# A change to a kernel

A Trainium2 kernel in Tile. Each change is traced through the code before it is run; then its result is given, and at the end why.

## The inputs

From the reference program:

~~~python
D_MODEL = 1024
BATCH = 1
SEQ = 512
DEPTH = 1
GRID_W = 64
CTX_LEN = 256
RWKV_HEADS = 8
RWKV_HEAD_DIM = 64
RWKV_WIDTH = RWKV_HEADS * RWKV_HEAD_DIM
DECAY_LORA = 64
ICLR_LORA = 64
GATE_LORA = 128
SGU_WIDTH = 512
SGU_GROUPS = 8
CHUNK = 128
N_EXPERTS = 32
TOP_K = 4
D_EXPERT = D_MODEL
SWIGLU_LIMIT = 7.0
SWIGLU_ALPHA = 1.702
ROW_BLOCK = 128
N_BRANCHES = 2
RMS_EPS = 1e-6
LN_EPS = 1e-5
GN_EPS = 64e-5
RWKV_SPLIT = (RWKV_WIDTH, RWKV_WIDTH, RWKV_WIDTH, DECAY_LORA, DECAY_LORA, ICLR_LORA, ICLR_LORA, GATE_LORA)
RWKV_COLS = 3 * RWKV_WIDTH + 2 * DECAY_LORA + 2 * ICLR_LORA + GATE_LORA
SGU_COLS = 2 * SGU_WIDTH
GATE_COLS = N_BRANCHES * D_MODEL
IN_COLS = RWKV_COLS + SGU_COLS + GATE_COLS
kernel_name = 'hybrid_rwkv7_chunksgu_moe_dit_layer'
_first_inputs = setup_inputs
_narrow_inputs = setup_inputs
~~~

The reference program's inputs, by name, type and shape:

~~~text
x: float32 [1, 512, 1024]
c: float32 [1, 1024]
ctx: float32 [1, 256, 1024]
c_ctx: float32 [1024]
w_ada: float32 [1, 1024, 6144]
b_ada: float32 [1, 6144]
norm1_g: float32 [1, 1024]
w_in: float32 [1, 1024, 4992]
shift_mu: float32 [1, 1920]
decay_w0: float32 [1, 2, 512]
decay_lora_b: float32 [1, 2, 64, 512]
iclr_a0: float32 [1, 2, 512]
iclr_lora_b: float32 [1, 2, 64, 512]
gate_lora_b: float32 [1, 128, 512]
k_k: float32 [1, 512]
k_a: float32 [1, 512]
r_k: float32 [1, 8, 64]
gn_w: float32 [1, 512]
gn_b: float32 [1, 512]
w_out_rwkv: float32 [1, 512, 1024]
sgu_ln_w: float32 [1, 512]
sgu_ln_b: float32 [1, 512]
sgu_w_spatial: float32 [1, 8, 128, 128]
sgu_b_spatial: float32 [1, 8, 128]
w_out_sgu: float32 [1, 512, 1024]
w_o: float32 [1, 1024, 1024]
norm2_g: float32 [1, 1024]
router_w: float32 [1, 1024, 32]
router_b: float32 [1, 32]
exp_w_gate: float32 [1, 32, 1024, 1024]
exp_b_gate: float32 [1, 32, 1024]
exp_w_up: float32 [1, 32, 1024, 1024]
exp_b_up: float32 [1, 32, 1024]
exp_w_down: float32 [1, 32, 1024, 1024]
exp_b_down: float32 [1, 32, 1024]
final_norm_g: float32 [1024]
~~~

## The kernel

This version passes the check below. Parts that the changes do not touch are left out, as marked.

~~~python
import math
from contextlib import ExitStack
import concourse.bass as bass
import concourse.tile as tile
from concourse import mybir
F32 = mybir.dt.float32
F32R = mybir.dt.float32r
BF = mybir.dt.bfloat16
I32 = mybir.dt.int32
U32 = mybir.dt.uint32
AF = mybir.ActivationFunctionType
OP = mybir.AluOpType
PSUM = bass.MemoryType.PSUM
DRAM = bass.MemoryType.DRAM
D = 1024
NCTX = 256
NLAT = 512
NT = NCTX + NLAT
NE = 32
ES = math.exp(-0.5)
FILLA = [2, 1, 1] * 16
UNIT = 6
NS0 = 8
TPOOL = 2
RAW = 6
# ... lines 26 to 32 stand in the diff
PRE, PRE1 = (5, 9, 12), (12, 13, 14)
S_END, S_AB, S_SUB, NSUB, S_BON = 14, 14, 17, 4, 16
C_TRI = 0
C_MSK = C_TRI + 260
C_MSKC = C_MSK + 256
C_BLK = C_MSKC + 64
C_HS = C_BLK + 128
C_M01 = C_HS + 160
C_TRIS = C_M01 + 2
NEARLY = C_TRIS + 128
C_IOTA = 0
# ... lines 44 to 50 stand in the diff
V_KK = V_MU + 15
V_KA = V_KK + 4
V_RK = V_KA + 4
V_GNW = V_RK + 4
V_GNB = V_GNW + 4
V_A0 = V_GNB + 4
NVEC = V_A0 + 8
def make_consts():
    import numpy as np
    c = np.zeros((128, NEARLY + NLATE), np.float32)
# ... lines 61 to 63 left out
    same = (p[:, None] // 64 == p[None, :] // 64)
# ... lines 65 to 90 left out
    l = c[:, NEARLY:]
    l[:, C_IOTA:C_IOTA + 128] = np.arange(128)
    l[:, C_IOTA1:C_IOTA1 + 128] = 1 + np.arange(128)
    c[:, C_TRIS:C_TRIS + 128] = p[:, None] < p[None, :]
    for i in range(4):
        l[:, C_TOK + 3 * i] = 128 * i
# ... lines 97 to 102 stand in the diff
            for j in range(0, 64, 32):
                hst[j + 2 * pr + h, 128 * pr + 64 * h:128 * pr + 64 * h + 64] = 1.0
    return c, hst, first
def layout(inp):
    import numpy as np
    g = {k: np.asarray(v) for k, v in inp.items()}
# ... lines 109 to 134 left out
    return bass.AP(tensor=ap1d.tensor, offset=ap1d.offset, ap=[[0, n]] + [list(x) for x in ap1d.ap])
class K:
    def __init__(self, tc, A, out):
        self.tc, self.nc, self.A, self.out = tc, tc.nc, A, out
# ... lines 139 to 141 left out
        mm(ps, aH, bH, start=first, stop=False)
        mm(ps, aL, bH, start=False, stop=False)
        return mm(ps, aH, bL, start=False, stop=last)
    def load(self, ap, shape, tag="raw", eng=None):
# ... lines 146 to 150 left out
    def split(self, raw, shape, pool_share=0.0):
        nc = self.nc
        n = shape[0] * shape[1]
        h = self.ring.tile([128, self.rn], F32R, name="wh")
        lo = self.ring.tile([128, self.rn], F32R, name="wl")
# ... lines 156 to 165 left out
    def consts(self):
        nc, A = self.nc, self.A
        cp = self.cpool
        self.late = cp.tile([128, NLATE], F32, name="late")
# ... lines 170 to 173 left out
        self.ident, self.sel2, self.selB, self.cls = first[:, 0:128], first[:, 128:130], first[0:44, 130:142], first[:, 142:148]
        self.eps = cp.tile([128, 6], F32, name="eps")
        for i, e in enumerate((1e-6, 1e-5, 64e-5, 1e-12, 7.0, 1.702 * 7.0)):
            nc.vector.memset(self.eps[:, i:i + 1], e)
    def ada_mm(self, n, ps):
        nc = self.nc
        nc.tensor.matmul(ps, self.sel4[:, n:n + 1].to_broadcast([44, 128]), self.bada, start=True, stop=False)
        for c in range(2):
            for h in range(2):
                raw = self.rB.tile([128, 1024], F32, name="raw").rearrange("p (a b) -> p a b", a=4)
                cs = slice(256 * c, 256 * c + 256)
# ... lines 185 to 213 left out
    def row_stats(self, x, pool, rs, n=1024):
        nc = self.nc
        junk = self.cH[:, 0:4, :].rearrange("p a b -> p (a b)")
        ss = pool.tile([128, 1], F32, name="ss")
        nc.scalar.activation(junk, x, AF.Square, accum_out=ss)
        sd = pool.tile([128, 1], F32, name="sd")
        nc.scalar.activation(sd, ss, AF.Sqrt, bias=self.eps[:, 0:1], scale=1.0 / n)
        nc.vector.reciprocal(rs, sd)
    def norm_in(self, tmp, x):
        nc = self.nc
        rs = tmp.tile([128, 1], F32, name="rs")
        self.row_stats(x, tmp, rs)
        nc.vector.tensor_scalar(x, x, rs, None, op0=OP.mult)
# ... lines 227 to 236 left out
        nc.scalar.activation(F, ps, AF.Copy, scale=mu(0))
# ... lines 238 to 247 left out
        nc.scalar.activation(F, ps, AF.Copy, scale=mu(0))
# ... lines 249 to 252 left out
        pl = self.ps.tile([128, 512], F32, name="acc")
        pc = self.ps.tile([128, 256], F32, name="b1") if ctx else None
# ... lines 255 to 265 left out
    def ada_row(self, j, tmp):
        nc = self.nc
        row = tmp.tile([1, 1024], F32, name="mrow", bufs=1)
        for h in range(2):
# ... lines 270 to 272 left out
            mH = tmp.tile([128, 512], F32R, name="mH", bufs=1)
# ... lines 274 to 277 left out
            pt = self.psK.tile([1, 512], F32, name="pt")
# ... lines 279 to 285 left out
    def start(self, pool, tmp, hcp):
        nc, A = self.nc, self.A
# ... lines 288 to 313 left out
        wa = [aload(2, 0, self.ring.tile([128, 2048], F32, name="wh").rearrange("p (a b) -> p a b", a=4))]
# ... lines 315 to 323 left out
        xT = tmp.tile([128, 8, NLAT], F32, name="xT", bufs=1)
# ... lines 325 to 351 left out
        ps = ada_tile("acc")
# ... lines 353 to 358 left out
        ps = ada_tile("acc")
# ... lines 360 to 368 left out
        H = self.ring.tile([128, 2048], F32R, name="wh").rearrange("p (a b) -> p a b", a=8)
        L = self.ring.tile([128, 2048], F32R, name="wl").rearrange("p (a b) -> p a b", a=8)
# ... lines 371 to 403 left out
        ps = ada_tile("acc")
# ... lines 405 to 412 left out
        ps = ada_tile("acc")
# ... lines 414 to 464 left out
    def proj_rwkv(self, pool, tmp):
        nc, A = self.nc, self.A
# ... lines 467 to 470 left out
        for dst, c0, m0, ctx in ((self.d_k, 512, 3, True), (self.d_v, 1024, 7, True), (self.d_r, 0, 11, False)):
            for c in range(2):
                raw = self.kraw if c0 == 512 and c == 0 else self.wload(w, 0, 8, c0 + 256 * c, 256)
# ... lines 474 to 530 left out
        nc, A = self.nc, self.A
# ... lines 532 to 546 left out
        self.P = {}
# ... lines 548 to 560 left out
        return bass.AP(tensor=x.tensor, offset=x.offset + t0, ap=[s[0], [t1 - t0, 2], [1, 256]])
    def pre_load(self, p):
        nc = self.nc
        W = self.W1
        G = self.P[p] = {}
        for n, src, bufs in (("k", self.d_k, 1), ("kk", self.d_kk, 1)):
# ... lines 567 to 570 left out
        cs = slice(128 * p, 128 * p + 128)
        A = self.A
# ... lines 573 to 582 left out
    def pre(self, p, sb):
        nc = self.nc
        W = self.W1
# ... lines 586 to 598 left out
        nc.scalar.activation(sg, sg, AF.Tanh, scale=0.5)
# ... lines 600 to 616 left out
        for d in range(2):
# ... lines 618 to 622 left out
            E = W.tile([128, 4, 65], F32, name="EIE")
# ... lines 624 to 685 left out
    def solve_sub(self, p, j0, j1):
# ... lines 687 to 689 left out
        if j0 == 0:
            M = G["M"] = W.tile([128, 32, 32], F32, name="Mu")
            T = G["T"] = W.tile([128, 32, 32], F32, name="Tu")
# ... lines 693 to 695 left out
        M, T = G["M"], G["T"]
# ... lines 697 to 702 left out
    def solve_join(self, p, half):
        nc = self.nc
        W = self.W1
        G = self.P[p]
        TT = self.TT[p % 2]
        if half == 0:
            T = G["T"]
# ... lines 710 to 734 left out
    def chain_prep(self, p, i):
        nc = self.nc
        W = self.W2
# ... lines 738 to 746 left out
        pt = self.psC.tile([128, 4, 128], F32, name="prep")
# ... lines 748 to 776 left out
    def chain(self, p, i):
        nc = self.nc
        W = self.W2
# ... lines 780 to 797 left out
        up = self.psC.tile([128, 2, 64], F32, name="ch", bufs=2)
# ... lines 799 to 836 left out
    def readout(self, p):
        nc = self.nc
        W = self.W2
# ... lines 840 to 844 left out
        ps = self.psR.tile([128, 512], F32, name="pre", bufs=2)
        nc.tensor.matmul(ps, blk, y, start=True, stop=True)
# ... lines 847 to 849 left out
        ps = self.psR.tile([128, 512], F32, name="pre", bufs=2)
        nc.tensor.matmul(ps, blk, sq, start=True, stop=True)
        nc.scalar.activation(sq, ps, AF.Sqrt, bias=self.eps[:, 2:3], scale=1.0 / 64)
# ... lines 853 to 891 left out
    def sgu(self, pool, tmp, step):
        nc, A = self.nc, self.A
        sb = A["sgu_b_spatial"]
        z = tmp.tile([128, 4, 512], F32, name="z")
        for c in range(4):
# ... lines 897 to 900 left out
            pt = self.ps.tile([128, 4, 128], F32, name="b1")
# ... lines 902 to 916 left out
        for i in range(4):
# ... lines 918 to 923 left out
            rs = tmp.tile([128, 1], F32, name="lrs", bufs=2)
# ... lines 925 to 937 left out
            ps = self.ps.tile([128, 4, 128], F32, name="acc")
# ... lines 939 to 957 left out
                ps = self.ps.tile([128, 512], F32, name="acc")
# ... lines 959 to 968 left out
        ps = self.psC.tile([128, 512], F32, name="fill")
# ... lines 970 to 980 left out
        nc.scalar.activation(g, ps, AF.Tanh, scale=0.5)
# ... lines 982 to 996 left out
    def merge_load(self, pool):
# ... lines 998 to 1004 left out
        for c in range(4):
            cs = slice(256 * c, 256 * c + 256)
# ... lines 1007 to 1020 left out
    def merge(self, keep):
        nc = self.nc
        self.mH = keep.tile([128, 8, 512], F32R, name="mH")
        acc = {}
        def part(o, k0, k1):
            if o not in acc:
                acc[o] = self.ps.tile([128, 512], F32, name="acc", bufs=6)
# ... lines 1028 to 1045 left out
    def wo_load(self, c):
        w = self.A["w_o"].rearrange("(k p) c -> p k c", p=128)
        cs = slice(256 * c, 256 * c + 256)
        H = self.mbW.tile([128, 8, 256], F32R, name="wh", bufs=4)
        L = self.mbW.tile([128, 8, 256], F32R, name="wh", bufs=4)
# ... lines 1051 to 1058 left out
    def project_out(self, c, H, L, tiles=range(4)):
        nc = self.nc
        cs = slice(256 * c, 256 * c + 256)
        for i in tiles:
            ps = self.ps.tile([128, 256], F32, name="acc", bufs=6)
# ... lines 1064 to 1071 left out
    def route_load(self, tmp, pool):
        nc, A = self.nc, self.A
# ... lines 1074 to 1081 left out
        self.oh = pool.tile([128, 4, 4, 32], F32, name="oh")
        self.mx = pool.tile([128, 4, 8], F32, name="mx")
        self.sel = tmp.tile([128, 4, 32], BF, name="sel")
        self.sums = tmp.tile([128, 3, 32], BF, name="sums")
# ... lines 1086 to 1088 left out
        self.tiles = {}
# ... lines 1090 to 1092 left out
        ps = self.ps.tile([128, 32], F32, name="acc", bufs=6)
# ... lines 1094 to 1096 left out
    def route_x(self, i, c0, c1):
        nc = self.nc
        tmp, g2 = self.rt[:2]
        if i not in self.tiles:
            self.tiles[i] = {"xg": tmp.tile([128, 1024], F32, name="xg", bufs=2), "ss": tmp.tile([128, 3], F32, name="ss", bufs=2), "n": 0}
        T = self.tiles[i]
        cs = slice(256 * c0, 256 * c1)
        x = self.xn[:, i, cs]
        nc.vector.tensor_mul(T["xg"][:, cs], x, g2[:, cs])
# ... lines 1106 to 1108 left out
    def route_T(self, i, c0, c1):
        nc = self.nc
        tmp, _, _, rw, _, _ = self.rt
        T = self.tiles[i]
# ... lines 1113 to 1115 left out
        pt = self.psN.tile([128, 4, 128], F32, name="b1")
# ... lines 1117 to 1119 left out
            nc.tensor.transpose(pt[:, j, :], T["xg"][:, 128 * k:128 * k + 128], self.ident)
# ... lines 1121 to 1124 left out
    def route_tile(self, i):
        nc = self.nc
        tmp, g2, sh2, rw, rb, _ = self.rt
        oh, sel = self.oh, self.sel
        iota = self.late[:, C_IOTA:C_IOTA + 128]
        T = self.tiles[i]
        ss, xg = T["ss"], T["xg"]
# ... lines 1132 to 1134 left out
        rs = tmp.tile([128, 1], F32, name="rs", bufs=2)
# ... lines 1136 to 1161 left out
    def route(self, tmp, pool):
        nc = self.nc
        oh, sel = self.oh, self.sel
        pp = self.ps.tile([128, 4, 32], F32, name="acc", bufs=6)
        with self.after(self.last_lg):
            nc.tensor.matmul(pp.rearrange("p a e -> p (a e)"), self.tri, sel.rearrange("p a e -> p (a e)"), start=True, stop=False)
            nc.tensor.matmul(pp[:, 1:].rearrange("p a e -> p (a e)"), self.ones, self.sums.rearrange("p a e -> p (a e)"), start=False, stop=True)
        self.pm1 = pool.tile([128, 4, 32], F32, name="pm1")
        nc.vector.scalar_tensor_tensor(self.pm1, pp, 1.0, sel, op0=OP.add, op1=OP.mult)
        self.pm = pool.tile([128, 4, 32], F32, name="pm")
        self.pos = pool.tile([128, 4, 32], F32, name="pos")
        nc.scalar.copy(self.pos, pp)
        self.tokb = pool.tile([128, 4, 3], BF, name="tokb")
        nc.vector.tensor_copy(self.tokb.rearrange("p a b -> p (a b)"), self.late[:, C_TOK:C_TOK + 12])
    def counts(self, pool):
        nc = self.nc
        nc.vector.tensor_scalar_add(self.pm, self.pm1, -1.0)
        pc = self.ps.tile([128, 32], F32, name="b1")
        ch = self.moe.tile([128, 4, 32], BF, name="ch")
        nc.vector.tensor_scalar(ch, self.pm, 0.0, None, op0=OP.is_ge)
        for j in range(4):
            nc.tensor.matmul(pc, self.ones, ch[:, j, :], start=(j == 0), stop=(j == 3))
        mc = self.moe.tile([128, 1], F32, name="mc")
        nc.vector.tensor_reduce(mc, pc, axis=mybir.AxisListType.X, op=OP.max)
        self.maxc = pool.tile([128, 1], I32, name="maxc")
        nc.vector.tensor_copy(self.maxc, mc)
    def scratch(self, *shape):
        t = self.mraw.tile([128, 2048], F32, name="raw", bufs=RAW)
# ... lines 1190 to 1209 stand in the diff
        dst = moe.tile([128, 4, 4], F32, name="dst")
# ... lines 1211 to 1274 stand in the diff
            nc.vector.tensor_copy(w[:, :, j, :], w[:, :, 0, :])
        yield
# ... lines 1277 to 1292 stand in the diff
            return self.fetched.pop((e, n))
        t = self.mraw.tile([128, 2048], F32, name="raw", bufs=RAW)
        v = t.rearrange("p (a b) -> p a b", a=2)
        if n < 8:
            k = 2 * (n % 4)
            src = A["exp_w_up" if n >= 4 else "exp_w_gate"][e].rearrange("(p k) f -> p k f", k=8)[:, k:k + 2, :]
# ... lines 1299 to 1303 left out
    def expert_prefetch(self):
        self.fetched = {}
        f = {(0, n): self.expert_raw(0, n) for n in range(RAW)}
        self.fetched = f
    def after(self, ins):
        from contextlib import nullcontext
# ... lines 1310 to 1312 left out
        h = self.mbW.tile([128, 2048], F32R, name="wh", bufs=4)
# ... lines 1314 to 1318 left out
        lo = self.mraw.tile([128, 2048], F32R, name="wl", bufs=WLB)
        self.nc.vector.tensor_sub(lo, t, h)
        return h, lo
    def block(self, ps, xs, k0, w, first, last):
        mm = self.nc.tensor.matmul
        xH, xL = xs
        wh, wl = w
        for kk in range(2):
            for c in range(2):
                cs = slice(1024 * kk + 512 * c, 1024 * kk + 512 * c + 512)
                mm(ps[:, c, :], xH[:, k0 + kk, :], wh[:, cs], start=first and kk == 0, stop=False)
                mm(ps[:, c, :], xL[:, k0 + kk, :], wh[:, cs], start=False, stop=False)
        for kk in range(2):
            for c in range(2):
                cs = slice(1024 * kk + 512 * c, 1024 * kk + 512 * c + 512)
                mm(ps[:, c, :], xH[:, k0 + kk, :], wl[:, cs], start=False, stop=last and kk == 1)
    def x_tiles(self):
        return [self.moex.tile([128, 8, 128], F32R, name=n, bufs=XB) for n in ("xH", "xL")]
    def gather_x(self, p, xT):
        nc = self.nc
        oh = self.moex.tile([128, 4, 2, 128], F32R, name="xg", bufs=2)
        io = self.late[:, C_IOTA1:C_IOTA1 + 128].rearrange("p (a b s) -> p a b s", a=1, b=1).to_broadcast([128, 4, 2, 128])
        pm = self.pm1[:, :, 2 * p:2 * p + 2].rearrange("p i (e s) -> p i e s", s=1).to_broadcast([128, 4, 2, 128])
        nc.vector.tensor_tensor(oh, io, pm, op=OP.is_equal)
        x = [self.x_tiles() for _ in range(2)]
        for j in range(2):
            xT[2 * p + j] = x[j]
        yield
        for q in range(4):
            for hl, src in enumerate((self.mH, self.mL)):
                ps = self.ps.tile([128, 2, 2, 128], F32, name="b1")
                for c in range(2):
                    for i in range(4):
                        nc.tensor.matmul(ps[:, c].rearrange("p e s -> p (e s)"), src[:, 2 * q + c, 128 * i:128 * i + 128],
                                         oh[:, i].rearrange("p e s -> p (e s)"), start=(i == 0), stop=(i == 3))
                for e in range(2):
                    nc.scalar.copy(x[e][hl][:, 2 * q:2 * q + 2, :], ps[:, :, e, :])
# ... lines 1356 to 1362 stand in the diff
            return
        if q == 0:
            xT[e] = self.x_tiles()
        pt = self.ps.tile([128, 4, 128], F32, name="b1")
        for j in range(4):
            k = 4 * q + j
            nc.tensor.transpose(pt[:, j, :], self.xg[e][:, 128 * k:128 * k + 128], self.ident)
        ks = slice(4 * q, 4 * q + 4)
        xH, xL = xT[e]
        nc.scalar.copy(xH[:, ks, :], pt)
        nc.vector.tensor_sub(xL[:, ks, :], pt, xH[:, ks, :])
    def bias_mm(self, ps, e, w):
        for c in range(2):
            self.nc.tensor.matmul(ps[:, c, :], self.selE[:, w, e:e + 1].to_broadcast([128, 128]), self.bias[:, 512 * c:512 * c + 512], start=True, stop=False)
    def gate_sig(self, E):
        nc = self.nc
        g = E["gp"].rearrange("p a b -> p (a b)")
        sg = E["sg"] = self.moe.tile([128, 1024], F32, name="sg")
        nc.scalar.activation(sg, g, AF.Relu, scale=-1.0, bias=self.eps[:, 4:5])
        nc.scalar.activation(sg, sg, AF.Sigmoid, scale=-1.702, bias=self.eps[:, 5:6])
    def gate_mul(self, E):
        g = E["gp"].rearrange("p a b -> p (a b)")
        gg = E["gg"] = self.moe.tile([128, 1024], F32, name="gg")
        self.nc.vector.scalar_tensor_tensor(gg, g, 7.0, E["sg"], op0=OP.min, op1=OP.mult)
    def up_clamp(self, E):
        u = E["u"] = self.moe.tile([128, 1024], F32, name="sg")
        self.nc.vector.tensor_scalar(u, E["up"].rearrange("p a b -> p (a b)"), 7.0, -7.0, op0=OP.min, op1=OP.max)
        E["a"] = self.moe.tile([128, 8, 128], F32, name="am")
    def up_half(self, E, h):
        v4 = lambda x: x[:, 512 * h:512 * h + 512].rearrange("t (p k) -> t k p", k=4)
        self.nc.vector.scalar_tensor_tensor(E["a"][:, 4 * h:4 * h + 4, :], v4(E["u"]), 1.0, v4(E["gg"]), op0=OP.add, op1=OP.mult)
    def turn(self, E, h):
        nc = self.nc
        pt = self.ps.tile([128, 4, 128], F32, name="b1")
        for k in range(4):
            nc.tensor.transpose(pt[:, k, :], E["a"][:, 4 * h + k, :], self.ident)
        aH = self.moe.tile([128, 4, 128], F32R, name="aH", bufs=2)
        aL = self.moe.tile([128, 4, 128], F32R, name="aL", bufs=2)
        nc.scalar.copy(aH, pt)
# ... lines 1402 to 1411 stand in the diff
        for c in range(2):
            cs = slice(512 * c, 512 * c + 512)
            bl = tmp.tile([128, 512], F32, name="biasf", bufs=1)
            for q in range(4):
                n = ("exp_b_gate", "exp_b_up")[q // 2]
                nc.sync.dma_start(bl[32 * q:32 * q + 32, :], A[n][:, cs])
            hi = tmp.tile([128, 512], F32R, name="biash", bufs=1)
            nc.scalar.copy(hi, bl)
            for q in range(2):
                nc.scalar.copy(self.bias[64 * q:64 * q + 32, cs], hi[64 * q:64 * q + 32])
                nc.gpsimd.tensor_sub(self.bias[64 * q + 32:64 * q + 64, cs], bl[64 * q + 32:64 * q + 64], hi[64 * q + 32:64 * q + 64])
        z = tmp.tile([128, 2, 32], F32, name="selz", bufs=1)
        nc.gpsimd.memset(z, 0.0)
        for j in range(4):
# ... lines 1426 to 1447 stand in the diff
        seq = []
        for r in range(NE + 1):
            if r < NE:
                seq += [(r, r, n, n) for n in range(4)]
            if r:
                seq += [(r, r - 1, 8 + n, 4 + n) for n in range(4)]
            if r < NE:
# ... lines 1455 to 1459 left out
        def low(i):
            if i < len(seq):
                lo[i] = self.wlow(*hi.pop(i))
        xT, Es = {}, {}
        g = self.gather_x(0, xT)
# ... lines 1465 to 1487 stand in the diff
                self.bias_mm(E["gp"], r, 0)
            elif pos == 1 and P:
                self.up_clamp(P)
                self.up_half(P, 0)
            elif pos == 2 and P:
                self.up_half(P, 1)
            elif pos == 4:
                P["dn"] = ps.tile([128, 2, 512], F32, name="dn", bufs=1)
                if r == NE:
                    self.x_load(1)
                    self.up_clamp(P)
# ... lines 1499 to 1504 stand in the diff
                self.gate_mul(E)
            elif pos == 8:
                E["up"] = ps.tile([128, 2, 512], F32, name="up", bufs=1)
# ... lines 1508 to 1513 stand in the diff
            elif pos < 8:
                k = pos - 4
                self.block(P["dn"], P["aT", k // 2], 2 * (k % 2), w, k == 0, k == 3)
            else:
                self.block(E["up"], X, 2 * (pos - 8), w, False, pos == 11)
            if P and pos == 2:
                self.turn(P, 0)
            elif pos == 4:
# ... lines 1522 to 1538 stand in the diff
        yield
        pt = self.ps.tile([128, 4, 128], F32, name="b1")
        for i in range(4):
            nc.tensor.transpose(pt[:, i, :], oh[:, i, :], self.ident)
        self.wT = self.keep[:, 0:512].rearrange("p (a b) -> p a b", a=4)
        nc.scalar.copy(self.wT, pt)
    def x_load(self, j):
        nc = self.nc
        for i, n in ((2 * j, "xH"), (2 * j + 1, "xL")):
            x = self.moex.tile([128, 1024], F32, name=n, bufs=XB)
            nc.sync.dma_start(x, self.d_xn[128 * i:128 * i + 128, :])
            self.xf.append(x)
        t = self.keep[:, 1024 + 1024 * j:2048 + 1024 * j]
        if j == 0:
            self.fin = t
            nc.sync.dma_start(t, bcast_rows(self.A["final_norm_g"]))
# ... lines 1555 to 1590 stand in the diff
        rs = pool.tile([128, 1], F32, name="rs", bufs=2)
        ss = pool.tile([128, 2], F32, name="ss", bufs=2)
        part = [slice(1024 // n * c, 1024 // n * (c + 1)) for c in range(n)]
        for c in range(n):
            nc.scalar.activation(o[:, part[c]], x[:, part[c]], AF.Square, accum_out=ss[:, c:c + 1])
        if n == 2:
            nc.vector.tensor_add(ss[:, 0:1], ss[:, 0:1], ss[:, 1:2])
        nc.scalar.activation(rs, ss[:, 0:1], AF.Sqrt, bias=self.eps[:, 0:1], scale=1.0 / 1024)
        nc.vector.reciprocal(rs, rs)
        for c in range(n):
            if i < TPOOL and pool is self.moe:
                nc.scalar.activation(o[:, part[c]], x[:, part[c]], AF.Copy, scale=rs[:, 0:1])
                nc.gpsimd.tensor_mul(o[:, part[c]], o[:, part[c]], self.fin[:, part[c]])
            else:
                nc.vector.scalar_tensor_tensor(o[:, part[c]], x[:, part[c]], rs, self.fin[:, part[c]], op0=OP.mult, op1=OP.mult)
            nc.sync.dma_start(self.out[128 * i:128 * i + 128, part[c]], o[:, part[c]])
    def overflow(self, tmp):
        nc, tc, A = self.nc, self.tc, self.A
        ds = bass.ds
        rv = nc.values_load(self.maxc[0:1, 0:1], min_val=0, max_val=512)
        with tc.If(rv > 128):
            scr = [self.mraw.tile([128, 2, 1024], F32, name="raw", bufs=RAW) for _ in range(2)]
            xg, y = scr[0][:, 0, :], scr[0][:, 1, :]
            xT, aT = (scr[1][:, j, :].rearrange("p (k t) -> p k t", k=8) for j in range(2))
# ... lines 1615 to 1617 left out
            with tc.For_i(0, NE, 1) as e:
                pme = tmp.tile([128, 4], F32, name="o_pme")
                nc.sync.dma_start(pme, self.d_pm[ds(e, 1)].rearrange("a p i -> p (a i)"))
                for b in range(1, 4):
                    oh = tmp.tile([128, 4, 128], BF, name="o_oh")
# ... lines 1623 to 1626 left out
                    ps = self.ps.tile([128, 2], F32, name="b1")
# ... lines 1628 to 1634 left out
                    for q in range(2):
                        pt = self.ps.tile([128, 4, 128], F32, name="b1")
# ... lines 1637 to 1639 left out
                    for h in range(2):
                        gu = []
                        for w, n in ((0, "gate"), (1, "up")):
                            pg = self.ps.tile([128, 512], F32, name=("gp", "up")[w], bufs=1)
                            for q in range(2):
                                wt = self.mbW.tile([128, 4, 512], F32, name="wh", bufs=4)
# ... lines 1646 to 1662 left out
                        pt = self.ps.tile([128, 4, 128], F32, name="b1")
# ... lines 1664 to 1667 left out
                        pd = self.ps.tile([128, 512], F32, name="dn", bufs=1)
                        for h in range(2):
                            wt = self.mbW.tile([128, 4, 512], F32, name="wh", bufs=4)
# ... lines 1671 to 1676 left out
            ga2 = self.row_tile(tmp, "o_ga2", self.d_mod[3])
            self.fin = self.row_tile(tmp, "o_fin", self.A["final_norm_g"])
            for i in range(4):
                x = self.xf[i]
                acc = xg
                nc.vector.memset(acc, 0.0)
                for k in range(4):
                    nc.gpsimd.indirect_dma_start(out=y, out_offset=None, in_=d2, in_offset=bass.IndirectOffsetOnAxis(ap=self.dst2[:, i, k:k + 1], axis=0))
                    nc.vector.scalar_tensor_tensor(acc, y, self.wts2[:, i, k:k + 1], acc, op0=OP.mult, op1=OP.add)
                nc.vector.tensor_mul(acc, acc, ga2)
                nc.vector.tensor_add(x, x, acc)
                self.final_norm(i, tmp, tmp.tile([128, 1024], F32, name="wh", bufs=1))
    def dyn_row(self, b, e, c0, n):
        return b[bass.ds(e, 1), c0:c0 + n].to_broadcast([128, n])
    def build(self):
        tc, nc = self.tc, self.nc
        with ExitStack() as st:
            ent = st.enter_context
            self.pool_every = PEV0
            self.cpool = ent(tc.tile_pool(name="consts", bufs=1))
            dram = ent(tc.tile_pool(name="dram", bufs=1, space=DRAM))
            self.d_yb = dram.tile([8, 128, 512], F32, name="d_yb")
            self.d_ga = dram.tile([8, 128, 512], F32, name="d_ga")
            self.d_gyb = dram.tile([8, 128, 512], F32, name="d_gyb")
# ... lines 1701 to 1709 stand in the diff
            self.d_v = dram.tile([4, 128, NT], F32, name="d_v")
            self.d_r = dram.tile([4, 128, NLAT], F32, name="d_r")
            self.d_ya = dram.tile([4, 128, NLAT], F32, name="d_ya")
            self.consts()
            self.small = ent(tc.tile_pool(name="small", bufs=1))
            early = ExitStack()
            er = early.enter_context
            self.early = er(tc.tile_pool(name="early", bufs=1, side="right"))
            self.cst = self.early.tile([128, NEARLY], F32, name="cst")
            ringB = ExitStack()
            rB = self.rB = ringB.enter_context(tc.tile_pool(name="ringB", bufs=2))
# ... lines 1721 to 1723 left out
            with tc.tile_pool(name="ring", bufs=2) as self.ring:
                with tc.tile_pool(name="hC", bufs=1) as hcp:
                    self.ps = psA.enter_context(tc.tile_pool(name="psA", bufs=2, space=PSUM))
                    with tc.tile_pool(name="tmpA", bufs=2) as tmp, tc.tile_pool(name="psS", bufs=1, space=PSUM) as self.psS:
# ... lines 1728 to 1733 left out
                    with tc.tile_pool(name="tmpB", bufs=1) as tmp, tc.tile_pool(name="psK", bufs=1, space=PSUM) as self.psK:
# ... lines 1735 to 1743 left out
            with tc.tile_pool(name="wk1b", bufs=1, side="right") as self.W1:
# ... lines 1745 to 1753 left out
                with tc.tile_pool(name="pr", bufs=1) as pool:
                    with tc.tile_pool(name="tmpC", bufs=1) as tmp:
                        self.sgu(pool, tmp, step)
                    with tc.tile_pool(name="tmpD", bufs=1) as tmp:
# ... lines 1758 to 1770 left out
            with tc.tile_pool(name="psC", bufs=1, space=PSUM) as self.psC:
# ... lines 1772 to 1777 left out
            self.psN = rt(tc.tile_pool(name="psN", bufs=2, space=PSUM, side="right"))
            mbL = self.mbL = ent(tc.tile_pool(name="moel", bufs=1, side="right"))
            self.mL = mbL.tile([128, 8, 512], F32R, name="mL")
            self.mbW = ent(tc.tile_pool(name="moew", bufs=1, side="right"))
            mb = self.mb = ent(tc.tile_pool(name="moeb", bufs=1, side="right"))
# ... lines 1783 to 1795 left out
            self.mraw = ent(tc.tile_pool(name="mraw", bufs=1))
            with tc.tile_pool(name="tmpG", bufs=1) as tmp:
# ... lines 1798 to 1825 left out
            self.ps = ent(tc.tile_pool(name="psB", bufs=2, space=PSUM))
            self.moex = ent(tc.tile_pool(name="moex", bufs=1))
            with tc.tile_pool(name="moe", bufs=1) as self.moe:
                self.experts()
            with tc.tile_pool(name="ovf", bufs=1) as tmp:
# ... lines 1831 to 1837 left out
    A = {}
# ... lines 1839 to 1845 left out
~~~

## The check

Each version is built for the chip and then run in the instruction-level simulator with its race detector on. The run must end, and the outputs must be finite and agree with the reference within bounds. A version can fail by a data race, a semaphore race, a deadlock, NaN or inf, wrong values, a read of memory that it has not written, or a refusal by the build. The simulator fills memory that was never written with NaN and refuses most reads of bytes that still belong to an earlier tile. Tile gives a tile its slot at its first write; tiles of one tag take their slots in the order in which the code first writes them, while other ready work may be reordered; a deadlock over slots is found when the kernel is built.

## Change 1, to the kernel above

~~~diff
--- before.py
+++ after.py
@@ -26,7 +26,8 @@
 NHOLD = 4
 NHOLD2 = 4
 XB = 3
-NMM = 4
+NMM = 2
+NTAB = 4096
 WLB = 3
 PEV0, PEV1 = 99, 4
 NW = [1, 2, 2, 0, 2, 0, 1, 2, 3, 2, 2, 2, 2]
@@ -44,7 +45,8 @@
 C_TOK = C_IOTA + 128
 C_EB = C_TOK + 12
 C_IOTA1 = C_EB + 32
-NLATE = C_IOTA1 + 128
+C_SPARE = C_IOTA1 + 128
+NLATE = C_SPARE + 1
 V_C = 0
 V_N1 = V_C + 16
 V_MU = V_N1 + 8
@@ -97,6 +99,7 @@
         l[:, C_TOK + 3 * i + 1] = p
         l[:, C_TOK + 3 * i + 2] = 1.0
     l[:, C_EB:C_EB + 32] = 1024.0 * np.arange(32)
+    l[:, C_SPARE] = NLAT + 1 + p
     hst = np.zeros((40, 512), np.float32)
     for pr in range(4):
         for h in range(2):
@@ -1190,20 +1193,13 @@
         n = math.prod(shape)
         names = "abcd"[:len(shape)]
         return t[:, :n].rearrange(f"p ({' '.join(names)}) -> p {' '.join(names)}", **dict(zip(names, shape)))
-    def weights(self, pool):
+    def places(self, pool):
         nc = self.nc
         moe = self.moe
         oh, mx = self.oh, self.mx
         ex = moe.tile([128, 4, 4], F32, name="ex")
         nc.vector.tensor_sub(ex, mx[:, :, 0:4], mx[:, :, 0:1].to_broadcast([128, 4, 4]))
         nc.scalar.activation(ex, ex, AF.Exp)
-        yield
-        sm = moe.tile([128, 4, 1], F32, name="sm")
-        nc.vector.tensor_reduce(sm.rearrange("p a b -> p (a b)"), ex, axis=mybir.AxisListType.X, op=OP.add)
-        nc.vector.reciprocal(sm, sm)
-        self.wts = pool.tile([128, 4, 4], F32, name="wts")
-        nc.vector.tensor_mul(self.wts, ex, sm.to_broadcast([128, 4, 4]))
-        yield
         eb = self.late[:, C_EB:C_EB + 32]
         pe = moe.tile([128, 4, 32], F32, name="pe")
         nc.vector.tensor_add(pe, self.pos, eb.rearrange("p (a e) -> p a e", a=1).to_broadcast([128, 4, 32]))
@@ -1211,64 +1207,63 @@
         t = self.scratch(4, 4, 32)
         nc.vector.tensor_mul(t, oh, pe.rearrange("p a (b e) -> p a b e", b=1).to_broadcast([128, 4, 4, 32]))
         nc.vector.tensor_reduce(dst, t, axis=mybir.AxisListType.X, op=OP.add)
-        yield
-        e_ = moe.tile([128, 4, 4], F32, name="dse")
+        e_ = self.e_ = moe.tile([128, 4, 4], F32, name="dse")
         t = self.scratch(4, 4, 32)
         nc.vector.tensor_mul(t, oh, eb.rearrange("p (a b e) -> p a b e", a=1, b=1).to_broadcast([128, 4, 4, 32]))
         nc.vector.tensor_reduce(e_, t, axis=mybir.AxisListType.X, op=OP.add)
-        yield
-        f = moe.tile([128, 4, 4], F32, name="dsf")
+        sm = moe.tile([128, 4, 1], F32, name="sm")
+        nc.vector.tensor_reduce(sm.rearrange("p a b -> p (a b)"), ex, axis=mybir.AxisListType.X, op=OP.add)
+        nc.vector.reciprocal(sm, sm)
+        self.wts = pool.tile([128, 4, 4], F32, name="wts")
+        nc.vector.tensor_mul(self.wts, ex, sm.to_broadcast([128, 4, 4]))
+        f = self.f_ = moe.tile([128, 4, 4], F32, name="dsf")
         nc.vector.tensor_sub(f, dst, e_)
-        big = moe.tile([128, 4, 4], F32, name="big")
+        big = self.big = moe.tile([128, 4, 4], F32, name="big")
         nc.vector.tensor_scalar(big, f, 128.0, None, op0=OP.is_ge)
         s = moe.tile([128, 4, 4], F32, name="dst")
-        nc.vector.scalar_tensor_tensor(s, e_, 0.125, f, op0=OP.mult, op1=OP.add)
-        self.slot = pool.tile([128, 4, 4], I32, name="slot")
-        nc.vector.scalar_tensor_tensor(self.slot, big, 8192.0, s, op0=OP.mult, op1=OP.add)
-        self.slot_table(pool)
-        self.f_, self.e_, self.big = f, e_, big
-    def weights_end(self, pool):
+        nc.vector.tensor_scalar(s, f, 32.0, None, op0=OP.mult)
+        nc.vector.scalar_tensor_tensor(s, e_, 1.0 / 1024, s, op0=OP.mult, op1=OP.add)
+        slot = pool.tile([128, 4, 4], I32, name="slot")
+        nc.vector.scalar_tensor_tensor(slot, big, 8192.0, s, op0=OP.mult, op1=OP.add)
+        tw = pool.tile([128, 4, 4, 2], F32, name="tw")
+        nc.vector.tensor_copy(tw[:, :, :, 1], self.wts)
+        lt = self.late[:, C_TOK:C_TOK + 12].rearrange("p (i c) -> p i c", c=3)
+        nc.vector.tensor_add(sm, lt[:, :, 0:1], lt[:, :, 1:2])
+        nc.vector.tensor_scalar_add(tw[:, :, :, 0], sm.to_broadcast([128, 4, 4]), 1.0)
+        for i in range(4):
+            for k in range(4):
+                nc.gpsimd.indirect_dma_start(out=self.d_tab[4 * i + k], out_offset=bass.IndirectOffsetOnAxis(ap=slot[:, i, k:k + 1], axis=0),
+                                             in_=tw[:, i, k, :], in_offset=None, bounds_check=128 * NE - 1, oob_is_err=False)
+        self.tab = self.scratch(16, NE, 2)
+        for j, t in enumerate(self.d_tab):
+            (nc.sync, nc.scalar)[j % 2].dma_start(self.tab[:, j], t.rearrange("(s e) a -> s e a", e=NE))
+    def slot_rows(self, pool):
+        nc = self.nc
+        moe = self.moe
+        v = moe.tile([128, NE, 2], F32, name="slv")
+        nc.vector.tensor_reduce(v, self.tab.rearrange("p j e a -> p e a j"), axis=mybir.AxisListType.X, op=OP.add)
+        self.wslot = pool.tile([128, NE], F32, name="wslot")
+        nc.vector.tensor_copy(self.wslot, v[:, :, 1])
+        em = moe.tile([128, NE], F32, name="slm")
+        nc.vector.tensor_scalar(em, v[:, :, 0], 0.0, None, op0=OP.is_equal)
+        self.slots = pool.tile([128, NE], I32, name="slots")
+        nc.vector.scalar_tensor_tensor(self.slots, em, 1025.0, v[:, :, 0], op0=OP.mult, op1=OP.add)
+        nc.vector.tensor_scalar_add(self.slots, self.slots, -1.0)
+        yield
+        nc.vector.tensor_scalar(em, em, self.late[:, C_SPARE:C_SPARE + 1], None, op0=OP.mult)
+        self.slotd = pool.tile([128, NE], I32, name="slotd")
+        nc.vector.scalar_tensor_tensor(self.slotd, v[:, :, 0], -1.0, em, op0=OP.add, op1=OP.add)
+    def sum_start(self, pool):
         nc = self.nc
         moe = self.moe
         oh = self.oh
-        f, e_, big = self.f_, self.e_, self.big
         self.keepR = self.mbL.tile([128, 4096], F32R, name="mL")
         self.keep = self.mb.tile([128, 4096], F32, name="mH")
-        wl = moe.tile([128, 4, 4], F32, name="ex")
-        nc.vector.tensor_mul(wl, self.wts, oh[:, :, :, NE - 1])
-        self.wlast = pool.tile([128, 4, 1], F32, name="wlast")
-        nc.vector.tensor_reduce(self.wlast.rearrange("p a b -> p (a b)"), wl, axis=mybir.AxisListType.X, op=OP.add)
-        yield
-        yield from self.down_bias(pool, oh)
-        yield
-        self.wts2 = pool.tile([128, 4, 4], F32, name="wts2")
-        nc.vector.tensor_mul(self.wts2, self.wts, big)
-        nc.vector.tensor_sub(self.wts, self.wts, self.wts2)
-        yield
-        g = moe.tile([128, 4, 4], F32, name="dst")
-        nc.vector.tensor_scalar_min(g, f, 127.0)
-        self.dsti = pool.tile([128, 4, 4], I32, name="dsti")
-        nc.vector.scalar_tensor_tensor(g, e_, 0.125, g, op0=OP.mult, op1=OP.add)
-        nc.vector.tensor_scalar_min(self.dsti, g, 128.0 * (NE - 1))
-        nc.vector.tensor_scalar(g, f, 128.0, -128.0, op0=OP.max, op1=OP.add)
-        self.dst2 = pool.tile([128, 4, 4], I32, name="dst2")
-        nc.vector.scalar_tensor_tensor(self.dst2, e_, 0.375, g, op0=OP.mult, op1=OP.add)
-    def slot_table(self, pool):
-        nc = self.nc
-        tok = pool.tile([128, 4], I32, name="tok")
-        lt = self.late[:, C_TOK:C_TOK + 12].rearrange("p (i c) -> p i c", c=3)
-        nc.vector.tensor_add(tok.rearrange("p (i c) -> p i c", c=1), lt[:, :, 0:1], lt[:, :, 1:2])
-        for i in range(4):
-            for k in range(4):
-                nc.gpsimd.indirect_dma_start(out=self.d_tab, out_offset=bass.IndirectOffsetOnAxis(ap=self.slot[:, i, k:k + 1], axis=0),
-                                             in_=tok[:, i:i + 1], in_offset=None, bounds_check=128 * NE - 1, oob_is_err=False)
-        self.slots = pool.tile([128, NE], I32, name="slots")
-        nc.gpsimd.dma_start(self.slots, self.d_tab.rearrange("(e s) a -> s (e a)", s=128))
-    def down_bias(self, pool, oh):
-        nc = self.nc
-        moe = self.moe
-        w = self.scratch(4, 3, 32)
-        u = self.scratch(4, 4, 32)
+        w = self.keep[:, 0:384].rearrange("p (i j e) -> p i j e", i=4, j=3)
+        u = self.keep[:, 512:1024].rearrange("p (i k e) -> p i k e", i=4, k=4)
+        b = self.keep[0:96, 1024:2048]
+        for j in range(3):
+            nc.sync.dma_start(b[32 * j:32 * j + 32, :], self.A["exp_b_down"])
         nc.vector.tensor_mul(u, oh, self.wts.rearrange("p a (k b) -> p a k b", b=1).to_broadcast([128, 4, 4, 32]))
         nc.vector.tensor_reduce(w[:, :, 0, :], u.rearrange("p a k e -> p a e k"), axis=mybir.AxisListType.X, op=OP.add)
         for j in range(1, 3):
@@ -1277,16 +1272,37 @@
         pt = self.ps.tile([96, 4, 128], F32, name="b1")
         for i in range(4):
             nc.tensor.transpose(pt[:, i, :], w[:, i].rearrange("p a e -> p (a e)"), self.ident)
-        self.wD = self.keepR[0:96, 0:512].rearrange("p (a b) -> p a b", a=4)
-        nc.scalar.copy(self.wD, pt)
-        nc.vector.tensor_sub(self.wD[32:64], pt[32:64], self.wD[32:64])
-        b = self.mraw.tile([96, 2048], F32, name="raw", bufs=RAW)[:, :1024]
-        for j in range(3):
-            nc.sync.dma_start(b[32 * j:32 * j + 32, :], self.A["exp_b_down"])
+        wD = self.keepR[0:96, 0:512].rearrange("p (a b) -> p a b", a=4)
+        nc.scalar.copy(wD, pt)
+        nc.vector.tensor_sub(wD[32:64], pt[32:64], wD[32:64])
         yield
-        self.bD = self.keepR[0:96, 512:1536]
-        nc.scalar.copy(self.bD, b)
-        nc.vector.tensor_sub(self.bD[64:96], b[64:96], self.bD[64:96])
+        bD = self.keepR[0:96, 512:1536]
+        nc.scalar.copy(bD, b)
+        nc.vector.tensor_sub(bD[64:96], b[64:96], bD[64:96])
+        yield
+        for i in range(4):
+            for c in range(2):
+                ps = self.ps.tile([128, 512], F32, name="b1")
+                nc.tensor.matmul(ps, wD[:, i, :], bD[:, 512 * c:512 * c + 512], start=True, stop=True)
+                o = self.keep[:, 2048 + 512 * c:2560 + 512 * c]
+                nc.scalar.copy(o, ps)
+            nc.sync.dma_start(self.d_acc[128 * i:128 * i + 128, :], self.keep[:, 2048:3072])
+            yield
+        nc.sync.dma_start(self.d_acc[NLAT:NLAT + 128, :], self.keep[:, 2048:3072])
+    def beyond(self, pool):
+        nc = self.nc
+        moe = self.moe
+        f, e_, big = self.f_, self.e_, self.big
+        self.wts2 = pool.tile([128, 4, 4], F32, name="wts2")
+        nc.vector.tensor_mul(self.wts2, self.wts, big)
+        g = moe.tile([128, 4, 4], F32, name="dst")
+        nc.vector.tensor_scalar(g, f, 128.0, -128.0, op0=OP.max, op1=OP.add)
+        self.dst2 = pool.tile([128, 4, 4], I32, name="dst2")
+        nc.vector.scalar_tensor_tensor(self.dst2, e_, 0.375, g, op0=OP.mult, op1=OP.add)
+        wl = moe.tile([128, 4, 4], F32, name="ex")
+        nc.vector.tensor_mul(wl, self.wts, self.oh[:, :, :, NE - 1])
+        self.wlast = pool.tile([128, 4, 1], F32, name="wlast")
+        nc.vector.tensor_reduce(self.wlast.rearrange("p a b -> p (a b)"), wl, axis=mybir.AxisListType.X, op=OP.add)
     def expert_raw(self, e, n):
         A = self.A
         if (e, n) in self.fetched:
@@ -1356,7 +1372,10 @@
                 yield
     def x_rows(self, e):
         t = self.xg[e] = self.moex.tile([128, 1024], F32, name="xg", bufs=2)
-        self.nc.gpsimd.indirect_dma_start(out=t, out_offset=None, in_=self.d_h2, in_offset=bass.IndirectOffsetOnAxis(ap=self.slots[:, e:e + 1], axis=0))
+        if e == NMM:
+            self.nc.gpsimd.memset(t, 0.0)
+        self.nc.gpsimd.indirect_dma_start(out=t, out_offset=None, in_=self.d_h2, in_offset=bass.IndirectOffsetOnAxis(ap=self.slots[:, e:e + 1], axis=0),
+                                          bounds_check=NLAT - 1, oob_is_err=False)
     def x_turn(self, e, q, xT):
         nc = self.nc
         if e not in self.xg:
@@ -1402,10 +1421,11 @@
         nc.vector.tensor_sub(aL, pt, aH)
         E["aT", h] = aH, aL
     def y_out(self, E):
-        y = E["y"] = self.moe.tile([128, 1024], F32, name="am")
-        self.nc.scalar.copy(y, E["dn"].rearrange("p a b -> p (a b)"))
-        if E["e"] < NE - 1:
-            self.nc.scalar.dma_start(self.d_y[128 * E["e"]:128 * E["e"] + 128, :], y)
+        nc = self.nc
+        e = E["e"]
+        y = self.moe.tile([128, 1024], F32, name="am")
+        nc.scalar.activation(y, E["dn"].rearrange("p a b -> p (a b)"), AF.Copy, scale=self.wslot[:, e:e + 1])
+        nc.gpsimd.indirect_dma_start(out=self.d_acc, out_offset=bass.IndirectOffsetOnAxis(ap=self.slotd[:, e:e + 1], axis=0), in_=y, in_offset=None, compute_op=OP.add)
     def expert_bias(self, tmp, m):
         nc, A = self.nc, self.A
         self.bias = m.tile([128, 1024], F32R, name="bias", bufs=1)
@@ -1426,22 +1446,24 @@
             nc.gpsimd.tensor_copy(z[32 * j:32 * j + 32, j // 2, :], self.ident[32 * j:32 * j + 32, 32 * j:32 * j + 32])
         self.selE = m.tile([128, 2, 32], F32R, name="selE", bufs=1)
         nc.gpsimd.tensor_copy(self.selE, z)
-        zi = tmp.tile([128, 32], I32, name="zi", bufs=1)
-        nc.gpsimd.memset(zi, 0)
-        nc.sync.dma_start(self.d_tab.rearrange("(p e) a -> p (e a)", p=128), zi)
+        zi = tmp.tile([128, 64], F32, name="zi", bufs=1)
+        nc.gpsimd.memset(zi, 0.0)
+        for t in self.d_tab:
+            nc.gpsimd.dma_start(t.rearrange("(p e) a -> p (e a)", p=128), zi)
     def experts(self):
         self.xf, self.xg = [], {}
         self.nsplit = 0
         ET = mybir.EngineType
         with self.tc.manual_schedule(engines={ET.PE, ET.Activation, ET.DVE}):
-            y = self.expert_chain()
-        self.finish(y)
+            self.expert_chain()
     def side(self):
+        yield from self.sum_start(self.small)
+        yield from self.slot_rows(self.small)
+        yield
         self.counts(self.small)
         yield
-        yield from self.weights(self.small)
-    def side_end(self):
-        yield from self.weights_end(self.small)
+        self.beyond(self.small)
+        yield
         yield from self.last_table()
     def expert_chain(self):
         ps = self.ps
@@ -1465,23 +1487,22 @@
         next(g)
         for i in range(3):
             high(i)
-            if i:
-                low(i - 1)
+        self.places(self.small)
+        low(0)
+        low(1)
         for _ in g:
             pass
-        gather, side, side_end = iter(()), self.side(), self.side_end()
+        side = self.side()
         for i, (r, e, n, pos) in enumerate(seq):
             high(i + 3)
             low(i + 2)
             if r < NE and pos == 0:
                 Es[r] = {"e": r}
             E, P = Es.get(r), Es.get(r - 1)
-            if pos == 0 and r % 2 == 1 and r + 1 < NMM:
-                gather = self.gather_x((r + 1) // 2, xT)
             if pos == 0:
                 X = xT.pop(r)
                 E["gp"] = ps.tile([128, 2, 512], F32, name="gp", bufs=1)
-                if NMM <= r + 2 < NE:
+                if 4 <= r + 2 < NE:
                     self.x_rows(r + 2)
                 if r == NE - 1:
                     self.x_load(0)
@@ -1499,6 +1520,9 @@
                     self.up_half(P, 0)
                     self.turn(P, 0)
                     self.up_half(P, 1)
+            elif r == NE and pos > 5:
+                self.x_sum(2 * pos - 12)
+                self.x_sum(2 * pos - 11)
             elif pos == (5 if P else 9) and E:
                 self.gate_sig(E)
             elif pos == (6 if P else 10) and E:
@@ -1508,6 +1532,8 @@
                 self.bias_mm(E["up"], r, 1)
             elif pos == 9:
                 self.y_out(P)
+                if r == NE - 1:
+                    self.sum_load()
             w = lo.pop(i)
             if pos < 4:
                 self.block(E["gp"], X, 2 * pos, w, False, pos == 3)
@@ -1522,17 +1548,13 @@
                 self.turn(P, 1)
             elif pos in (6, 8) and r < NE and P:
                 self.x_turn(r + 1, pos // 2 - 3, xT)
-            if r == 1:
-                next(gather, None)
-            next(side if r < 2 else side_end, None)
-        self.y_out(P)
-        return P["y"]
+            next(side, None)
+            if r == 1 and pos in (3, 5):
+                self.x_rows(2 + (pos == 5))
+        self.finish(P)
     def last_table(self):
         nc = self.nc
-        z = self.mraw.tile([128, 2048], F32, name="raw", bufs=RAW)[0:1, :1024]
-        nc.vector.memset(z, 0.0)
-        nc.scalar.dma_start(self.d_y[128 * (NE - 1):128 * (NE - 1) + 1, :], z)
-        oh = self.scratch(4, 128)
+        oh = self.keep[:, 512:1024].rearrange("p (a b) -> p a b", a=4)
         io = self.late[:, C_IOTA:C_IOTA + 128].rearrange("p (a s) -> p a s", a=1).to_broadcast([128, 4, 128])
         nc.vector.tensor_tensor(oh, io, self.pm[:, :, NE - 1:NE].to_broadcast([128, 4, 128]), op=OP.is_equal)
         nc.vector.tensor_mul(oh, oh, self.wlast.to_broadcast([128, 4, 128]))
@@ -1555,36 +1577,47 @@
         else:
             self.ga2 = t
             nc.sync.dma_start(t, bcast_rows(self.d_mod[3]))
-    def finish(self, y):
-        nc = self.nc
-        yg = {}
-        for i in range(4):
-            for k in range(4):
-                if k % 2 == 0:
-                    t = self.mraw.tile([128, 2, 1024], F32, name="raw", bufs=RAW)
-                yg[i, k] = t[:, k % 2, :]
-                nc.gpsimd.indirect_dma_start(out=yg[i, k], out_offset=None, in_=self.d_y, in_offset=bass.IndirectOffsetOnAxis(ap=self.dsti[:, i, k:k + 1], axis=0))
+    def sum_load(self):
+        self.sums = []
+        for j in range(2):
+            t = self.mraw.tile([128, 2, 1024], F32, name="raw", bufs=RAW)
+            self.nc.sync.dma_start(t, self.d_acc[256 * j:256 * j + 256, :].rearrange("(i p) d -> p i d", p=128))
+            self.sums += [t[:, 0, :], t[:, 1, :]]
+    def x_sum(self, i):
+        self.nc.vector.tensor_mul(self.sums[i], self.sums[i], self.ga2)
+        self.nc.vector.tensor_add(self.xf[i], self.xf[i], self.sums[i])
+    def finish(self, P):
+        nc = self.nc
+        dn = P["dn"]
+        y = self.moe.tile([128, 1024], F32, name="am")
+        for c in range(2):
+            cs = slice(512 * c, 512 * c + 512)
+            nc.vector.tensor_mul(y[:, cs], dn[:, c, :], self.ga2[:, cs])
+        pss = []
         for i in range(4):
             x = self.xf[i]
-            ps = self.ps.tile([128, 2, 512], F32, name=("gp", "up")[i % 2], bufs=1)
-            dg = self.keep[:, 512 + 256 * (i % 2):768 + 256 * (i % 2)].rearrange("p (a b) -> p a b", a=2)
-            for k in range(2):
-                nc.scalar.activation(dg[:, k, :], self.ident, AF.Copy, scale=self.wts[:, i, k:k + 1])
+            ps = self.ps.tile([128, 2, 512], F32, name=("gp", "up", "dn", "gp")[i], bufs=1)
             for c in range(2):
                 cs = slice(512 * c, 512 * c + 512)
-                for k in range(2):
-                    nc.tensor.matmul(ps[:, c, :], dg[:, k, :], yg[i, k][:, cs], start=(k == 0), stop=False)
-                nc.tensor.matmul(ps[:, c, :], self.wD[:, i, :], self.bD[:, cs], start=False, stop=False)
+                nc.tensor.matmul(ps[:, c, :], self.ident, x[:, cs], start=True, stop=False)
                 nc.tensor.matmul(ps[:, c, :], self.wT[:, i, :], y[:, cs], start=False, stop=True)
-            acc = self.mbW.tile([128, 2048], F32, name="wh", bufs=4)[:, :1024]
-            nc.vector.scalar_tensor_tensor(acc, yg[i, 2], self.wts[:, i, 2:3], ps.rearrange("p a b -> p (a b)"), op0=OP.mult, op1=OP.add)
-            nc.vector.scalar_tensor_tensor(acc, yg[i, 3], self.wts[:, i, 3:4], acc, op0=OP.mult, op1=OP.add)
+            o = self.mbW.tile([128, 2048], F32, name="wh", bufs=4)[:, :1024]
+            pf = ps.rearrange("p a b -> p (a b)")
+            rs = self.moe.tile([128, 1], F32, name="rs", bufs=2)
+            ss = self.moe.tile([128, 1], F32, name="ss", bufs=2)
+            nc.scalar.activation(o, pf, AF.Square, accum_out=ss)
+            nc.scalar.activation(rs, ss, AF.Sqrt, bias=self.eps[:, 0:1], scale=1.0 / 1024)
+            nc.vector.reciprocal(rs, rs)
             n = 1 + (i == 3)
             for c in range(n):
                 cs = slice(1024 // n * c, 1024 // n * (c + 1))
-                nc.vector.tensor_mul(acc[:, cs], acc[:, cs], self.ga2[:, cs])
-                nc.vector.tensor_add(x[:, cs], x[:, cs], acc[:, cs])
-            self.final_norm(i, self.moe, acc, n)
+                nc.vector.scalar_tensor_tensor(o[:, cs], pf[:, cs], rs, self.fin[:, cs], op0=OP.mult, op1=OP.mult)
+                nc.sync.dma_start(self.out[128 * i:128 * i + 128, cs], o[:, cs])
+            pss.append(pf)
+            if i == 0:
+                nc.scalar.copy(x, pf)
+        for i in range(1, 4):
+            nc.scalar.copy(self.xf[i], pss[i])
     def final_norm(self, i, pool, o, n=1):
         nc = self.nc
         x = self.xf[i]
@@ -1701,9 +1734,9 @@
             self.d_mod = dram.tile([4, 1024], F32, name="d_mod")
             self.d_h2 = dram.tile([NLAT, 1024], F32, name="d_h2")
             self.d_xn = dram.tile([NLAT, 1024], F32, name="d_xn")
-            self.d_y = dram.tile([(NE - 1) * 128 + 1, 1024], F32, name="d_y")
+            self.d_acc = dram.tile([NLAT + 128, 1024], F32, name="d_acc")
             self.d_y2 = dram.tile([NE, 3, 128, 1024], F32, name="d_y2")
-            self.d_tab = dram.tile([NE * 128, 1], I32, name="d_tab")
+            self.d_tab = [dram.tile([128 * NE, 2], F32, name=f"d_tab{j}") for j in range(16)]
             self.d_pm = dram.tile([NE, 128, 4], F32, name="d_pm")
             self.d_k = dram.tile([4, 128, NT], F32, name="d_k")
             self.d_kk = dram.tile([4, 128, NT], F32, name="d_kk")
~~~

### Trace

1. The hunks, in order.
   - Constants: `NMM` goes from 4 to 2, and `NTAB` and the column `C_SPARE` (`NLAT + 1 + p`) are added.
   - `weights` becomes `places`. It is no longer a generator and makes two `scratch(4, 4, 32)` tiles and `self.tab = self.scratch(16, NE, 2)`, all of tag "raw" in `mraw`. It also makes `slot`, `tw`, 16 scatters into `d_tab[...]` and 16 loads.
   - `slot_rows`, `sum_start` and `beyond` are new; `slot_table` and `down_bias` go.
   - `x_rows`: a memset for e == 2 and a bounds-checked gather.
   - `y_out`: scales by `wslot` and accumulates into `d_acc` through `slotd`.
   - `expert_bias`: zeroes 16 tables.
   - `expert_chain`: three `high`, then `places`, then `low(0)`, `low(1)`; one `side` generator; `x_rows(2)` and `x_rows(3)` at r = 1.
   - `last_table`, `sum_load`, `x_sum`, `finish`: the sum comes from `d_acc`, and PSUM tags gp, up, dn, gp are used.
   - DRAM: `d_acc` of 640 rows and 16 tables of 4096 by 2.

2. Constants and table arithmetic. `e_` is 1024·e and `f` is the place in the expert. The slot is `f*32 + e_/1024`, so place 127 of expert 31 gives 4095, which equals `128 * NE - 1`. Place 128 gives at least 4096 and also gets 8192, so it is dropped. The table is read as `"(s e) a -> s e a"`, matching s·32 + e. The payload is token + 1 and weight. One of 16 tables holds a given slot, because a slot belongs to one (token, k), so the sum over j restores it. This closes.

3. Is any row repeated in one accumulate? `slotd = v0 - 1 + em`. A filled slot gives its token, and a token occurs once per expert. An empty slot s has v0 = 0 and `em` = 513 + s, giving 512 + s. All 128 rows are distinct and at most 639, within the 640 rows of `d_acc`. The Trainium skill warns that a repeated destination row in one scatter loses an addend; none repeats here. The rows 512 to 639 are written by `self.d_acc[NLAT:NLAT + 128, :]` first. Accumulates by different experts hit the same rows, but they are separate instructions on one DRAM tile, which Tile tracks. This closes.

4. Do `slots` and `slotd` exist in time? For r = 0 there are eight trips (pos 0 to 3 and 8 to 11), so eight `next(side)`. The visible yields of `sum_start` are one after the copies, one after `wD`, one after `bD` and four in the loop, seven in all. The eighth call reaches the first yield of `slot_rows`, past `self.slots`. `x_rows(2)` comes at r = 1, pos 3, after the twelfth call. `slotd` is made on the ninth, and `y_out` first runs at r = 1, pos 9. This closes.

5. Empty rows in the gather. An empty slot gives index 1024, above `NLAT - 1`, so that row of `t` is not written. `oh` of `gather_x(0)` took one of two "xg" slots; the memset at e == 2 covers one more if slots rotate; later tiles find finite data of earlier ones. Whether unwritten rows under e >= 3 count as another tile's bytes rests on how the simulator books a bounds-checked gather, which nothing printed decides. This remains a possible fault, not a certain one, and it comes late.

6. The raw slots. `mraw` tag "raw" has `bufs=RAW`, that is 6. `expert_prefetch` does `f = {(0, n): self.expert_raw(0, n) for n in range(RAW)}`, which makes six tiles of that tag, (0,0) to (0,5). `expert_raw` reads `self.fetched` at once, and neither `experts` nor `expert_chain` calls the prefetch, so it stands in an earlier left-out part. All six slots are taken on entry to the chain.

7. What releases one of them? `high(i)` splits off `h` in "wh" from a raw tile; its exact lines are left out, but `low` does `lo[i] = self.wlow(*hi.pop(i))`, and the kept lines of that function are `lo = self.mraw.tile(... name="wl", bufs=WLB)` and `self.nc.vector.tensor_sub(lo, t, h)`. So `t`, the raw tile, is read again in the low part, on the Vector engine. A raw slot is free only after its `low`.

8. The new order is then:
   `for i in range(3): high(i)`
   `self.places(self.small)`
   `low(0)`
   `low(1)`
   After the three `high` calls, the raw tiles of n = 0, 1, 2 each still have a reader to come, and n = 3, 4, 5 have none of their readers traced yet. Free raw slots: 6 − 6 = 0.

9. Inside `places`, `t = self.scratch(4, 4, 32)` asks for a seventh raw tile, and its first write is `nc.vector.tensor_mul(t, oh, pe...)`. This needs a slot, hence the end of `low(0)` at the earliest, which is `tensor_sub(lo, t, h)` on the same engine and later in the code.

10. Could the scheduler bring `low(0)` forward? The chain runs under `self.tc.manual_schedule(engines={ET.PE, ET.Activation, ET.DVE})`. DVE is in the set, so its instructions keep the order in which they are written. The `tensor_mul` stands before the `tensor_sub` on that queue. With this order held, once the multiply waits, nothing behind it on that queue runs. `places` has no yield, so no `low` can be traced in its middle either.

11. Did the earlier form have the same trouble? There, `if i: low(i - 1)` made `low(0)` and `low(1)` before the loop, and the first trip did `low(2)` before `next(side ...)`. Three raw slots were released ahead of any scratch on the DVE order, against the one fetch that follows. The count agrees with the passing code and shows that moving the two `low` calls behind `places` is what removes the free slots.

12. Could a scratch tile be served by the prefetch being first written later? Tiles of one tag are first written in code order, and the prefetched ones come first. The three `high` calls depend on the first three of them in any case. No way out there. The cycle is: `tensor_mul` into scratch waits for the release of raw (0,0); the release waits for `tensor_sub` in `low(0)`; that stands behind `tensor_mul` on DVE.

13. The rest, briefly. `finish` takes "gp", "up", "dn", "gp": `y` is made from `dn` before the third tile is written, and the fourth "gp" waits on `nc.scalar.copy(x, pf)` for i = 0, issued before it. `x_sum` at r = 32, pos 6 and 7 covers i = 0 to 3, and `ga2` was loaded by `x_load(1)` at pos 4. `y[:, cs]` takes one PSUM input per vector instruction. `keep[:, 512:1024]` is reused by `last_table` after `u` was read. Nothing earlier than the raw cycle appears.

14. Weighing. The slot cycle of steps 6 to 12 follows from printed lines, the only assumption being that the manual schedule holds DVE in code order; it is met while the kernel is built. The unwritten gather rows of step 5 are only possible and would come at run time. The forecast is a deadlock over the "raw" slots, found by the build.

Verdict before the run: it deadlocks (chance of passing: 9 in 100).

### Result

The version deadlocked.

~~~text
DeadlockException: Deadlock detected!
Tile mH_8347 (needed by I-8348, InstDMACopy from kernel.py::1266) is waiting for a slot of tag 'mH' (without tag= or offset=, a tile's tag is its name) of pool 'moeb' (bufs=1); all of that tag's slots are held by mH_7170.
Tile raw_8145 (needed by I-8146, InstTensorTensor from kernel.py::1208) is waiting for a slot of tag 'raw' (without tag= or offset=, a tile's tag is its name) of pool 'mraw' (bufs=6); all of that tag's slots are held by raw_8090, raw_8092, raw_8094, raw_8096, raw_8098, raw_8100.
Tile b1_8261 (needed by I-8262, InstMatmult from kernel.py::1368) is waiting for a slot of tag 'b1' (without tag= or offset=, a tile's tag is its name) of pool 'psB' (bufs=2); all of that tag's slots are held by b1_8239, b1_8250.
If the tiles on a line above must be live at the same time, raise bufs= for their tag or give some of them another tag.
  line 1875, in kernel: with tile.TileContext(nc) as tc:
~~~

## Trying a fix

Steps 6 to 12 already found this: `raw_8145`, needed at line 1208, is the first `scratch` of `places`, and `raw_8090` to `raw_8100` are the six prefetched tiles. The waits for `b1_8261` and `mH_8347` likely follow, behind `places` and its unfilled `tab` loads on the Activation queue.

~~~diff
--- before.py
+++ after.py
@@ -1488,7 +1488,7 @@
         for i in range(3):
             high(i)
-        self.places(self.small)
         low(0)
         low(1)
+        self.places(self.small)
         for _ in g:
             pass
~~~

The two `low` calls now free two raw slots before `places` on the Vector engine. Its two scratch tiles take them, and `tab` takes the first scratch's slot after its reduce, so three requests fit. Four prefetched tiles plus `tab` leave one slot over, and `low(2)` follows. No tile is added. The main risk was hidden until now: gather rows left unwritten from e = 3 on may be refused or hold NaN. Chance of passing: 62 in 100.

The patched version passed the check.

The run confirms the order: with `low(0)` and `low(1)` ahead of `places`, the build completes and the check passes; the patched version was not run on a chip. The patch cures the fault and gives up only the head start of `places` over those two subtractions. That the "b1" and "mH" waits followed from the raw one was a guess, marked likely; both are gone. The feared gather rows drew no objection, so the single memset in `x_rows` needs no mending for the check.

## Why change 1 failed

The message shows a tile's first write waiting for a slot of its tag, and a slot is free only after the last use of the tile in it. Here that last use is the subtraction in `wlow`, on an engine whose order `manual_schedule` holds as written. In the kernel before the change, `low(0)` to `low(5)` precede the first scratch, which comes on the fourth `next(side)`.

On a chip. The build stops while the instructions are being ordered, so no program exists and nothing reaches a chip.

The trace in hindsight. The forecast was right. Steps 7 to 10 and step 12 decided it. Step 11 is false in "Three raw slots were released ahead of any scratch". In the old code the first scratch comes on the fourth `next(side)`, after `low(0)` to `low(5)`: six released, with one new raw tile, by `high(6)`. The conclusion drawn there still holds. Step 10 assumed that the manual schedule keeps DVE order, and step 6 assumed that left-out lines run the prefetch; the six holders in the message and the pass of the patched version fit both. Step 14 is therefore false in calling the first of these "the only assumption". Step 5's doubt was not reached by the failing run, which stopped in the build. The patched version keeps `x_rows` as it was and passed, so the check accepts those rows.

To carry over. When a call that takes slots from a shared tag is moved ahead of the instruction that releases them, and the engine's order is held by hand, count the slots free at that point, and count as taken the slot of every tile that still has a later use.
